# A change to a kernel

A Trainium2 kernel in raw Bass. Each change is traced through the code before it is run; then its result is given, and at the end why.

## The inputs

From the reference program:

~~~python
D_MODEL = 1024
BATCH = 1
SEQ = 512
DEPTH = 2
CHUNK = 128
RET_HEADS = 4
RET_QK_DIM = 128
RET_V_DIM = 256
RET_QK_WIDTH = RET_HEADS * RET_QK_DIM
RET_V_WIDTH = RET_HEADS * RET_V_DIM
GMLP_GROUPS = 4
GMLP_WIDTH = D_MODEL
GMLP_GROUP_DIM = GMLP_WIDTH // GMLP_GROUPS
POOL_WINDOWS = (2, 4, 8, 16)
POOL_GROUPS = 4
POOL_WIDTH = D_MODEL
POOL_GROUP_DIM = POOL_WIDTH // POOL_GROUPS
N_BRANCH = 3
BRANCH_WIDTH = D_MODEL
D_FF = 4 * D_MODEL
N_MOD = 6
ROPE_BASE = 10000.0
EPS = 1e-6
SPLITS = (RET_QK_WIDTH, RET_QK_WIDTH, RET_V_WIDTH, RET_V_WIDTH,
          GMLP_WIDTH, GMLP_WIDTH, POOL_WIDTH, N_BRANCH * D_MODEL)
D_IN = 2 * RET_QK_WIDTH + 2 * RET_V_WIDTH + 2 * GMLP_WIDTH + POOL_WIDTH + N_BRANCH * D_MODEL
N_A_LAYERS = DEPTH // 2
N_B_LAYERS = DEPTH - N_A_LAYERS
A_HEADS = 16
A_HEAD_DIM = D_MODEL // A_HEADS
A_QKV_WIDTH = 3 * A_HEADS * A_HEAD_DIM
Q_BLOCK = 128
B_GROUPS = ((128, 1), (512, 4), (2048, 16))
B_N_GROUPS = len(B_GROUPS)
B_HEADS_PER_GROUP = 8
def setup_inputs(seed=0):
    out = dict(first_inputs(seed))
    for name, value in second_inputs(seed + 1).items():
        if name != "x":
            out[name + "_2"] = value
    return out
def setup_inputs(seed=0):
    import zlib
    import numpy as np
    out = dict(_drawn_inputs(seed))
    spreads = {}
    factors = {'norm1': 4.821,
     'norm2': 3.449,
     'bs_gmlp': 2.72,
     'vnorm_gmlp': 8.0,
     'b_pool': 29.19,
     'kv_norm_g_2': 3.232,
     'ffn_conv_b_2': 2.869}
    for name, (base, spread) in spreads.items():
        noise = np.random.default_rng([zlib.crc32(name.encode()), seed]).standard_normal(out[name].shape)
        drawn = base * np.exp(spread * noise) if base else spread * noise
        out[name] = __import__('jax').numpy.asarray(drawn.astype(out[name].dtype))
    for name, factor in factors.items():
        out[name] = (out[name] * factor).astype(out[name].dtype)
    return out
~~~

## The kernel

This version passes the check below. Parts that the changes do not touch are left out, as marked.

~~~python
from contextlib import ExitStack, contextmanager
import numpy as np
import concourse.bass as bass
from concourse import mybir
F32 = mybir.dt.float32
F32R = mybir.dt.float32r
I32 = mybir.dt.int32
ACT = mybir.ActivationFunctionType
ALU = mybir.AluOpType
AX = mybir.AxisListType
P = 128
S = 512
D = 1024
KT = D // P
# ... lines 15 to 22 left out
RING = 4
# ... lines 24 to 43 left out
W_KV, W_MIX, W_FFN, W_FIN, W_FIN1, W_CW, W_CB, W_BF, W_ALL = 0, 8, 24, 40, 48, 56, 56 + 264, 56 + 352, 56 + 368
# ... lines 45 to 68 left out
def build(nc, stream, first, xT, cvec, pos, consts, decay, tables, vec1, ws, bs, vec2, wf, outT):
    with ExitStack() as ctx:
        def sb(name, shape, dt=F32):
            return ctx.enter_context(nc.sbuf_tensor(name, shape, dt))
        def sem(name):
            return ctx.enter_context(nc.semaphore(name))
# ... lines 75 to 84 left out
        with nc.sbuf_tensor("halved", [P, 3 * KT, S], F32R) as halved:
            pass
        act3 = sb("act3", [P, 3 * KT, S])
        halfB, halfA, halfM = halved[:, KT:2 * KT], halved[:, 0:KT], halved[:, 2 * KT:3 * KT]
        A, B, M = act3[:, 0:KT], act3[:, KT:2 * KT], act3[:, 2 * KT:3 * KT]
# ... lines 90 to 98 left out
        v2 = sb("v2", [P, W_ALL])
# ... lines 100 to 120 left out
        Mf = act3[:, 2 * KT:3 * KT].rearrange("p k s -> p (k s)")
# ... lines 122 to 129 left out
        sumH, sumL, root_sq = halved[:, 4], halved[:, 5], act3[:, 7]
        meanF = meanR[:].bitcast(F32)
        root_y = yF[:, 14 * S:16 * S].rearrange("p (a s) -> p a s", a=2)
# ... lines 133 to 139 left out
        out_A = lambda p: (act3[:, 17], act3[:, 16]) if p % 2 else (yF[:, S:2 * S], tab[:, 2560:3072])
# ... lines 141 to 157 left out
            at = (7 - p % 2 + KT * hp) * S
            return hF[:, at:at + S - P]
        score_bank = lambda h, j: (6, 7, 4 if h < 2 else 1, 6)[j]
        ROW_UNITS = ((0, 1), (2,), (3,))
        N_ROW_UNITS = A_HEADS // 2 * len(ROW_UNITS)
        row_cols = lambda it: slice(P, 3 * P) if it == 1 else slice(0, (it + 1) * P)
        A_BLOCKS = [(j, hp) for j in range(TT) for hp in range(2)]
        a_bank = lambda p, hp, j: 7 if p == j == 0 and hp else 3 * hp + min(j, 2)
        a_col = lambda j: 256 if j == 3 else 0
        wfraw = tab[:, 1792:1920]
        lf = tab[:, 1280:1664].rearrange("p (a b) -> p a b", a=6)
        distT, distR = dist[:, 0:S], dist[:, S:2 * S]
        def block_B(p, g, j):
            n = 12 * p + 4 * g + j
            return hF[:, n * 192:(n + 1) * 192] if n < 42 else st[:].rearrange("p a s -> p (a s)")[
                :, (n - 42) * 192:(n - 41) * 192]
        def values_into_B(first, n, g, j):
            v = block_B(first, g, j)
            return bass.AP(v.tensor, v.offset, [v.ap[0], (12 * 192, n), (128, 2), (1, 64)])
        def hi_B(n):
            return tabR[:, n] if n < 4 else scrR[:, (n - 4) * S:(n - 3) * S]
        def bias_B(hp, half):
            if hp and not half:
                return scr[:, 2 * S:2 * S + 256]
            at = 1152 + 512 * hp + 256 * (half - hp)
            return stF[:, at:at + 256]
        b_width = lambda u: S - P if u == 1 else S
        b_bank = lambda U: 2 * ((U + 1) % 2) if U else 4
        def probs_B(u, hp):
            at = (2 * u + hp) % 4 * S + (P if u == 1 else 0)
            return (tab if u >= 2 else yF)[:, at:at + b_width(u)]
        def summed_B(p, hp):
            at = (4 + 2 * (p % 2) + hp) * S
            return yF[:, at:at + S]
# ... lines 192 to 198 stand in the diff
        by_residue = lambda a: a.rearrange("p (b r) -> p r b", r=4)
        c_all = pb[:, 6:8]
        def first_at(n):
            if n < 8:
                return yF[:, n * TILE:(n + 1) * TILE]
            return act3[:, KT + 2 * (n - 8):KT + 2 * (n - 8) + 2].rearrange("p a s -> p (a s)")
        wfHL = scrR[:, 2 * S:2 * S + KT * 32].rearrange("p (k n) -> p k n", k=KT)
        midH, midL = halved[:, KT:2 * KT], halved[:, 2 * KT:3 * KT]
        gain2 = sb("gain2", [P, 8])
        stat2 = sb("stat2", [P, 16])
        r_first, r_resid = stat2[:, 0:4], stat2[:, 8:12]
        r_tok = stat[:, 8:12]
        mcol = sb("mcol", [P, 64])
        negc = sb("negc", [P, 64])
        landed = [sem(f"landed{s}") for s in range(RING)]
        first_in = [sem(f"first_in{n}") for n in range(N_FIRST)]
        shift_full = sem("shift_full")
        hi_ready = sem("hi_ready")
        lo_ready = sem("lo_ready")
        tile_done = sem("tile_done")
        half_full = sem("half_full")
        token_full = sem("token_full")
        bank_free = sem("bank_free")
        st_free = sem("st_free")
        setup_in = sem("setup_in")
        pos_in = sem("pos_in")
        vec_in = sem("vec_in")
        tab_in = sem("tab_in")
        ws_ready = sem("ws_ready")
        layer_done = sem("layer_done")
        c_act = sem("c_act")
        r_turned = sem("r_turned")
        c_in = sem("c_in")
        x_in = [sem(f"x_in{n}") for n in range(4)]
# ... lines 233 to 291 left out
        sT_summed = sem("sT_summed")
        sT_full = sem("sT_full")
        sT_exp = sem("sT_exp")
        sT_masked = sem("sT_masked")
        pv_full = sem("pv_full")
        pv_out = sem("pv_out")
        dist_in = sem("dist_in")
        b_hi = sem("b_hi")
        b_bias = sem("b_bias")
        b_row_full = sem("b_row_full")
        b_row_max = sem("b_row_max")
        b_max_full = sem("b_max_full")
        b_max = sem("b_max")
        b_max_row = sem("b_max_row")
        bT_full = sem("bT_full")
        bT_biased = sem("bT_biased")
        bT_exp = sem("bT_exp")
        b_pv_full = sem("b_pv_full")
        b_summed = sem("b_summed")
        b_total = sem("b_total")
        b_product = sem("b_product")
        b_y_hi = sem("b_y_hi")
        b_pv_out = sem("b_pv_out")
        second_mean = sem("second_mean")
        kv_rounded = sem("kv_rounded")
        r_copied = sem("r_copied")
        resid_full = sem("resid_full")
        resid_ready = sem("resid_ready")
        t_ready = sem("t_ready")
        u_ready = sem("u_ready")
        c_ready = sem("c_ready")
        product = sem("product")
        product_hi = sem("product_hi")
        conv_done = sem("conv_done")
# ... lines 326 to 331 stand in the diff
        b_row_bank = lambda c: 4 if c % 2 else 6
        B_MAX_AT = 40
        B_FIRST_AT = 46
        B_OPERANDS_AT = (0, 2, 5, 7)
        @block.sync
        def _(sp):
            freed = Count()
            def into_ring(n):
                sp.wait_ge(lo_ready, freed.next())
                sp.dma_start(raw[:, n % RING], stream[n]).then_inc(landed[n % RING], 16)
            def into_place(a, b):
                for m in range(a, b):
                    sp.dma_start(first_at(m), first[m]).then_inc(first_in[m], 16)
            sp.dma_start(cs[:, 0], cvec).then_inc(c_in, 16)
            sp.dma_start(scr[:, 0:S].bitcast(I32), pos).then_inc(pos_in, 16)
            sp.dma_start(cst[:, C_EDGE:C_ALL], consts[:, C_EDGE:C_ALL]).then_inc(freq_in, 16)
            sp.dma_start(cst[:, 0:C_FOLD], consts[:, 0:C_FOLD]).then_inc(setup_in, 16)
            for n in range(4):
                sp.dma_start(x[:, 2 * n:2 * n + 2], xT[:, 2 * n:2 * n + 2]).then_inc(x_in[n], 16)
            into_place(0, 3)
            into_ring(0)
            into_place(3, 4)
            into_ring(1)
            into_place(4, 6)
            into_ring(2)
            into_place(6, 8)
            into_ring(3)
            into_place(8, N_FIRST)
            sp.dma_start(cst[:, C_FOLD:C_EDGE], consts[:, C_FOLD:C_EDGE]).then_inc(fold_in, 16)
            early = 3 * RING
            for n in range(RING, early):
                into_ring(n)
                if n == early - 4:
                    sp.dma_start(tab[:, 0:2048], decay).then_inc(dec_in, 16)
            with repeat(sp, (TILES - early) // RING, {freed: RING}) as i:
                for s in range(RING):
                    sp.wait_ge(lo_ready, freed.next())
                    sp.dma_start(raw[:, s], stream[bass.ds(i * RING + (early + s), 1)].rearrange("a p c -> (a p) c")
# ... lines 370 to 376 stand in the diff
        def _(pool):
            pool.dma_start(v1[:], vec1).then_inc(vec1_in, 16)
            pool.dma_start(v2[:], vec2).then_inc(vec_in, 16)
            banks, layers, vecs, sq, osq, osr, lr = Count(4), Count(), Count(), Count(), Count(), Count(), Count()
            def sum_squares():
                pool.wait_ge(squared, sq.next())
                for k in range(1, KT - 2):
                    pool.wait_ge(squared, sq.next())
                    pool.tensor_tensor(A[:, 0], A[:, 0], A[:, k], ALU.add)
                    pool.drain()
                for k, c, full in ((KT - 2, HALF[0], 1), (KT - 2, HALF[1], 0), (KT - 1, HALF[1], 1)):
                    pool.wait_ge(squared, sq.next(2 if k == KT - 2 and not full else 1))
                    pool.tensor_tensor(A[:, 0, c], A[:, 0, c], A[:, k, c], ALU.add)
                    ins = pool.drain()
                    if full:
                        ins.then_inc(sq_sum, 1)
            def sum_last():
                pool.wait_ge(squared, sq.next())
                for k in range(1, KT - 3):
                    pool.wait_ge(squared, sq.next())
                    pool.tensor_tensor(A[:, 0], A[:, 0], A[:, k], ALU.add)
                    pool.drain()
                for half, c in enumerate(HALF):
                    for k in (KT - 3,) if half else (KT - 3, KT - 2):
                        pool.wait_ge(squared, sq.next(2 if half else 1))
                        pool.tensor_tensor(A[:, 0, c], A[:, 0, c], A[:, k, c], ALU.add)
                        ins = pool.drain()
                    ins.then_inc(sq_sum, 1)
            def sum_all(double=False, split=False):
                for k in range(KT):
                    pool.wait_ge(squared, sq.next(2 if double else 1))
                    if k:
                        pool.tensor_tensor(A[:, 0], A[:, 0], A[:, k], ALU.add)
                        if double:
                            pool.tensor_tensor(B[:, 0], B[:, 0], B[:, k], ALU.add)
                        pool.drain()
                if split:
                    pool.sem_inc(late_added, 1)
# ... lines 415 to 417 left out
                pool.sem_inc(sq_sum, 1)
# ... lines 419 to 427 left out
            for l in range(LAYERS):
# ... lines 429 to 432 left out
                pool.sem_inc(ws_seen, 1)
# ... lines 434 to 476 left out
            pool.wait_ge(bank_free, banks.next(12))
            for p in range(B_PAIRS):
                if p:
                    pool.wait_ge(b_row_max, 4 * p)
                for hp in range(2):
                    for g, (half, at) in enumerate(((0, 0), (1, 0), (1, P))):
                        w = 256 if g == 0 else P
                        h = C_SLOPE + 8 * g + 2 * p + hp
                        pool.tensor_scalar(bias_B(hp, half)[:, at:at + w],
                                           distR[:, half * 256 + at:half * 256 + at + w],
                                           cst[:, h:h + 1], None, ALU.mult)
                pool.drain().then_inc(b_bias, 1)
            pool.wait_ge(bT_exp, 1)
            pool.memset(yF[:, 2 * S:4 * S].rearrange("p (h s) -> p h s", h=2)[:, :, 0:P], 0.0)
            pool.drain()
            for p in range(B_PAIRS):
                if p >= 2:
                    pool.wait_ge(b_total, p - 1)
                for u in (1, 2):
                    for hp in range(2):
                        pool.wait_ge(bT_exp, 2 * (4 * p + u) + hp + 1)
                        total = summed_B(p, hp)
                        if u == 1:
                            first, second = (yF[:, (2 * n + hp) * S:(2 * n + hp + 1) * S] for n in range(2))
                            pool.tensor_tensor(total, first, second, ALU.add)
                        else:
                            natural = total.rearrange("p (b r) -> p b r", r=4)
                            part = probs_B(u, hp).rearrange("p (r b) -> p b r", r=4)
                            pool.tensor_tensor(natural, natural, part, ALU.add)
                        pool.drain().then_inc(b_summed, 1)
                if p >= 2:
                    pool.wait_ge(b_y_hi, p - 1)
                    pool.tensor_tensor(yBL[:, p - 2], out_B(p - 2)[1], yBH[:, p - 2].bitcast(F32), ALU.subtract)
                    pool.drain().then_inc(y_ready, 1)
# ... lines 511 to 516 stand in the diff
            h_k, y_k, half_k = Count(), Count(), Count()
            sq, rope, sc, vn, mix = (Count() for _ in range(5))
            qs = Count()
            on, ss, rs, squares, rounded = Count(1), Count(), Count(), Count(), Count()
            pe.sem_inc(tile_done, 4)
            pe.sem_inc(o_full, 1)
            def three(out, whi, wlo, ahi, alo, first, last):
                pe.matmul(out, whi, ahi, start=first, stop=False)
                pe.matmul(out, whi, alo, start=False, stop=False)
                return pe.matmul(out, wlo, ahi, start=False, stop=last)
            def tile_T(s, aH, aL, ks=KT, ready=None, ada=False, between={}):
                pe.wait_ge(lo_ready, tiles.next(5 if ada and s == 3 else 1))
                pe.wait_ge(bank_free, banks.next())
                for k in range(ks):
                    if k in between:
                        between[k]()
                    if ready is not None:
                        pe.wait_ge(ready[0], ready[1] + k + 1)
                    w = slice(k * P, (k + 1) * P)
                    ins = three(pb[:, s], hi[:, s, w], lo[:, s, w], aH[:, k], aL[:, k], k == 0, k == ks - 1)
                ins.then_inc(tile_done, 1)
            def first_T(aH, aL, ready, ks=KT, between={}):
                for k in range(ks):
                    if k in between:
                        between[k]()
                    w = slice(k * P, (k + 1) * P)
                    if ready[0] is h_ready:
                        pe.wait_ge(h_rounded, rounded.next())
                    else:
                        pe.wait_ge(ready[0], ready[1] + k + 1)
                    for s in range(3):
                        if k == 0:
                            pe.wait_ge(lo_ready, tiles.next())
                            pe.wait_ge(bank_free, banks.next())
                        pe.matmul(pb[:, s], hi[:, s, w], aH[:, k], start=k == 0, stop=False)
# ... lines 552 to 749 left out
            def last_tiles_halved(aH, aL):
                for s in (2, 3):
                    pe.wait_ge(lo_ready, tiles.next())
                    pe.wait_ge(bank_free, banks.next())
                    half_tile(s, s, aH, aL, HALF[0]).then_inc(half_full, 1)
                half_tile(2, 6, aH, aL, HALF[1], {3: lambda: half_sums(0)}).then_inc(tile_done, 1)
                half_spread(0)
                half_tile(3, 7, aH, aL, HALF[1]).then_inc(tile_done, 1)
            def final_mean(half):
                pe.wait_ge(sq_sum, ss.next())
                for k in (0, KT - 2, KT - 1) if half else (0, KT - 1):
                    if k:
                        pe.wait_ge(squared, squares.next((2 if k == KT - 2 else 1) if half else KT))
                    ins = pe.matmul(pb[:, 4 + half, HALF[0]], meanF.to_broadcast([P, P]), A[:, k, HALF[half]],
                                    start=k == 0, stop=k == KT - 1)
                ins.then_inc(summed, 1)
            def final_tiles(aH, aL, ks):
                for s in (1, 2, 3):
                    pe.wait_ge(lo_ready, tiles.next())
                    pe.wait_ge(bank_free, banks.next())
                    half_tile(s, s, aH, aL, HALF[0], ks=ks).then_inc(half_full, 1)
                pe.wait_ge(bank_free, banks.value(-1))
                half_tile(1, 0, aH, aL, HALF[1], {3: lambda: final_mean(0)}, ks).then_inc(tile_done, 1)
                half_tile(2, 6, aH, aL, HALF[1], ks=ks).then_inc(tile_done, 1)
                half_tile(3, 7, aH, aL, HALF[1], ks=ks).then_inc(tile_done, 1)
            def first_tiles_halved(h0):
                for half, c in enumerate(HALF):
# ... lines 777 to 833 left out
            for l in range(LAYERS):
# ... lines 835 to 843 left out
                v_tok = act3[:, KT:2 * KT].rearrange("p (j a) s -> p j (a s)", j=TT)
# ... lines 845 to 1015 left out
            for g in range(2):
                for s in range(RING):
                    pe.wait_ge(lo_ready, tiles.next())
                    for t in range(TT):
# ... lines 1020 to 1029 left out
                        elif s == RING - 1:
# ... lines 1031 to 1037 left out
                        if t % 2:
# ... lines 1039 to 1044 left out
                            elif u == N_ROW_UNITS + 2:
                                row_maxima()
            def scores_A(p):
# ... lines 1048 to 1061 left out
                for j in range(TT):
# ... lines 1063 to 1066 left out
                    elif j < 2:
# ... lines 1068 to 1073 left out
            def values_A(p):
# ... lines 1075 to 1077 left out
                elif p:
# ... lines 1079 to 1143 left out
            def scores_B(U):
                p, u = U // 4, U % 4
                g, w, at = max(0, u - 1), b_width(u), b_bank(U)
                q, k = act3[:, 4 * g + p], act3[:, 12 + 4 * g + p]
                if U in (1, 2):
                    pe.wait_ge(bank_free, banks.value(-2 * U))
                elif U:
# ... lines 1151 to 1185 left out
            for g in range(3):
                for s in range(RING):
                    pe.wait_ge(lo_ready, tiles.next())
                    for t in range(TT):
# ... lines 1190 to 1199 left out
                        elif s == RING - 1:
# ... lines 1201 to 1244 left out
        def _(act):
# ... lines 1246 to 1249 left out
            act.sem_inc(bank_free, 4)
            def tick(s, static=None, ada=False):
# ... lines 1252 to 1259 left out
                act.activation(hi[:, s], raw[:, s], ACT.Copy).then_inc(hi_ready, 1)
# ... lines 1261 to 1267 left out
            def to_st(s, scale=1.0, bias=0.0, func=ACT.Identity, bank=None):
                act.wait_ge(st_free, stf.next())
                b = s if bank is None else bank
                act.activation(st[:, s:s + 1], pb[:, b:b + 1], func, bias=bias, scale=scale).then_inc(bank_free, 1)
            def tiles_T(n, drain, uses_st=True, last=False, peel=False, ada=False, x_steps={}):
                def body(i, first=False):
                    for s in range(RING):
# ... lines 1275 to 1278 left out
                        elif s or not first:
# ... lines 1280 to 1303 left out
            def square(k):
                act.activation(act3[:, at(k)], x[:, at(k)], ACT.Square).then_inc(squared, 1)
            def root(a=0, b=4):
                act.wait_ge(summed, sums.next())
                act.activation(stat[:, 8 + a:8 + b], pb[:, 4, a:b], ACT.Sqrt, bias=epsc, scale=1.0 / D).then_inc(rooted, 1)
            xa, hs = Count(), Count()
            def to_x_halved(shift, peel=False):
# ... lines 1311 to 1313 left out
                def rounded(half, k):
                    c = HALF[half]
# ... lines 1316 to 1323 left out
                square_of(KT - 2, HALF[0])
                square_of(KT - 1, HALF[0])
                root(0, 2)
                tick(3)
                square_of(KT - 2, HALF[1])
                for k in range(4):
                    rounded(0, k)
                square_of(KT - 1, HALF[1])
# ... lines 1332 to 1341 left out
            def to_late(dst, gain, double=False, second=None):
                def work(k):
                    act.wait_ge(x_added, xa.next())
                    act.activation(dst[:, k], x[:, k], ACT.Identity, bias=0.0, scale=gain[:, k:k + 1]).then_inc(h_rounded, 1)
                    square(k)
                    if double:
                        act.activation(B[:, k], x[:, k], ACT.Square, scale=v2[:, W_FIN1 + k:W_FIN1 + k + 1]).then_inc(squared, 1)
                    if second is not None:
                        act.activation(yH[:, k], x[:, k], ACT.Identity, bias=0.0, scale=second[:, k:k + 1]
# ... lines 1351 to 1353 left out
            def wide_rows():
                tick(0)
                act.wait_ge(late_added, la.next())
                act.activation(sumH, A[:, 0], ACT.Copy).then_inc(late_rounded, 1)
                act.wait_ge(summed, sums.next())
                act.activation(rows, pb[:, 5], ACT.Abs_reciprocal_sqrt, bias=epsc, scale=-2.0)
# ... lines 1360 to 1370 left out
            def late_rows(double=False):
# ... lines 1372 to 1377 left out
                act.activation(rows, pb[:, 5], ACT.Copy).then_inc(r_copied, 1)
            def round_h(shift=None, tick_at=None):
                for k in range(KT):
                    if k == tick_at:
                        tick(0)
                    act.wait_ge(h_scaled, hs.next())
                    act.activation(hH[:, k], st[:, k % 4], ACT.Identity, bias=0.0 if shift is None else shift[:, k:k + 1]
                                   ).then_inc(h_rounded, 1)
            act.wait_ge(c_in, 16)
            act.activation(cs[:, 1], cs[:, 0], ACT.Silu).then_inc(c_act, 1)
            for k in range(KT):
                if k % 2 == 0:
                    act.wait_ge(x_in[k // 2], 16)
                square(k)
            act.wait_ge(freq_in, 16)
            act.activation(cs[:, 2, 0:1], epsc, ACT.Sqrt)
            act.wait_ge(trig_arg, 1)
            act.activation(cosT, sinT, ACT.Abs)
            root()
            def first_hi(s):
                split.next()
                act.wait_ge(landed[s], land[s].next(16))
                act.activation(hi[:, s], raw[:, s], ACT.Copy).then_inc(hi_ready, 1)
            first_hi(0)
            for k in range(KT):
                act.wait_ge(xr_ready, k + 1)
                act.wait_ge(mod_ready, k + 1)
                scale, shift = geff[:, k:k + 1], mod[:, k:k + 1]
                act.activation(hH[:, k], A[:, k], ACT.Identity, bias=shift, scale=scale).then_inc(h_rounded, 1)
                if k == KT - 1:
                    continue
                if k >= 4:
                    act.wait_ge(h_pool, k - 3)
                act.activation(st[:, k % 4], A[:, k], ACT.Identity, bias=shift, scale=scale)
                act.drain().then_inc(h_full, 1)
                if k < RING - 1:
# ... lines 1414 to 1419 stand in the diff
                def drain(i, s):
                    to_st(s, func=ACT.Identity if s % 2 else ACT.Sigmoid)
                tiles_T(16, drain, ada=ada)
            of, means, oa = Count(1), Count(), Count()
            for l in range(LAYERS):
                def drain_to(first, func):
                    def drain(i, s):
                        act.activation(act3[:, at(i * RING + s + first), :], pb[:, s:s + 1], func
                                       ).then_inc(bank_free, 1)
                    return drain
                def drain_tok(first, func):
                    def drain(i, t):
                        act.activation(act3[:, bass.ds(i + first + 2 * t, 1), :], pb[:, t:t + 1], func
                                       ).then_inc(bank_free, 1)
                    return drain
                tiles_T(8, lambda i, s: None, uses_st=False, peel=True)
                tiles_N(2, drain_tok(8, ACT.Copy))
                def head_out(h):
                    for e in range(2):
                        o = pb[:, 2 + 2 * (h % 2) + e]
                        act.wait_ge(o_full, of.next())
                        act.activation(A[:, h + 4 * e], o, ACT.Copy)
                        act.activation(Osq[h % 2][:, e * S:(e + 1) * S], o, ACT.Square, scale=R_V ** -0.5
                                       ).then_inc(osq_ready, 1)
                def root_of(h):
                    act.wait_ge(summed, sums.next())
                    if h >= 2:
                        act.wait_ge(o_normed, 1 + 8 * l + 2 * (h - 1))
                    act.activation(r_head(h), pb[:, mean_bank(h)], ACT.Abs_reciprocal_sqrt, bias=epsc)
                    act.drain()
                    act.activation(rr_head(h), r_head(h), ACT.Square).then_inc(rooted, 1)
                def rounded_sum(h):
                    act.wait_ge(osq_added, oa.next())
                    act.activation(sqH(h), Osq[h % 2][:, 0:S], ACT.Copy).then_inc(osq_rounded, 1)
# ... lines 1454 to 1472 left out
                for n in range(KT):
# ... lines 1474 to 1477 left out
                    act.activation(A[:, n], pb[:, s], ACT.Copy).then_inc(bank_free, 1)
                pairs()
                for g in range(4):
                    tick(g)
                    act.wait_ge(tile_done, done.next())
                    for e in range(2):
                        n = 2 * g + e
                        to_st(n % 4, scale=v1[:, span(l * V_ALL + (V_PS + n), 1)], bias=bpps[:, n:n + 1])
# ... lines 1486 to 1498 left out
            def conv_ffn(layer):
                wide_rows()
                first = 0
                for j, n in enumerate(SLABS):
# ... lines 1503 to 1508 left out
                    for i in range(2 * n):
# ... lines 1510 to 1516 left out
                        w, b = (v2[:, a + layer * k * UP + ch:a + layer * k * UP + ch + 1] for a, k in (
                            (W_CW + 2 * UP, 3), (W_CB, 1)))
                        act.wait_ge(u_ready, us.next())
                        act.activation(A[:, s], st[:, s], ACT.Identity, scale=w, bias=b).then_inc(c_ready, 1)
                        if i % 2 == 0 and m:
                            act.wait_ge(product, pr.next())
                            act.activation(midH[:, m - 1], A[:, 2 * (m - 1) % RING], ACT.Copy).then_inc(product_hi, 1)
# ... lines 1524 to 1529 left out
            def split_hi(first):
                for n in range(8):
# ... lines 1532 to 1536 left out
                    act.activation(halved[:, first + n], st[:, s], ACT.Copy).then_inc(qk_hi, 1)
            split_hi(0)
            act.wait_ge(f_full, 1)
            act.activation(zT[0:32], pb[0:32, 4], ACT.Copy).then_inc(zT_ready, 1)
# ... lines 1541 to 1543 left out
            act.activation(lf[:, 2], lf[:, 1], ACT.Exp, scale=-1.0)
# ... lines 1545 to 1548 left out
            for g in range(2):
                for s in range(RING):
                    tick(s)
                if g:
                    act.wait_ge(max_full, 1)
                    for a in (0, 64):
                        act.activation(mRow[a:a + 16], pb[0:16, 7], ACT.Copy, scale=-1.0).then_inc(max_row, 1)
                    done.next(RING)
                for t in range(2 if g else TT):
# ... lines 1558 to 1562 left out
                    act.activation(values_into(4 * g, 4, t), src, ACT.Identity, bias=0.0, scale=r_tok[:, t:t + 1])
# ... lines 1564 to 1572 left out
            def values_out_A(p):
# ... lines 1574 to 1577 left out
                act.activation(o, pb[:, pv_bank(p, 0)], ACT.Copy).then_inc(pv_out, 1)
                act.wait_ge(pv_full, 2 * p + 2)
                act.activation(l, pb[:, pv_bank(p, 1)], ACT.Copy).then_inc(pv_out, 1)
# ... lines 1581 to 1586 left out
            late_tiles(to_late(yH, v2[:, W_FFN:W_FFN + 8]), ACT.Abs_reciprocal_sqrt)
            conv_ffn(0)
            late_tiles(to_late(hH, v2[:, W_MIX + 8:W_MIX + 16], second=v2[:, W_KV:W_KV + 8]))
            late_rows()
            act.activation(scr[:, S:2 * S].rearrange("p (r b) -> p r b", r=4), by_residue(pb[:, 5]), ACT.Copy
                           ).then_inc(r_turned, 1)
            tiles_T(24, lambda i, s: None, uses_st=False, peel=True)
            def max_rows():
                act.wait_ge(b_max, 1)
                for a in (0, 64):
                    act.activation(cRow[a:a + 8], pb[0:8, 6], ACT.Copy, scale=-1.0).then_inc(b_max_row, 1)
                    act.activation(mRow[a:a + 8].rearrange("p (r b) -> p r b", r=4), by_residue(pb[0:8, 6]), ACT.Copy,
                                   scale=-1.0).then_inc(b_max_row, 1)
            def operands(p):
# ... lines 1601 to 1605 left out
                for n in range(6):
                    act.activation(hi_B(n), act3[:, 12 * (n // 3) + 4 * (n % 3) + p], ACT.Copy)
                act.drain().then_inc(b_hi, 1)
            for g in range(3):
# ... lines 1610 to 1616 left out
                for t in range(TT):
# ... lines 1618 to 1620 left out
                    act.activation(values_into_B(0, 3, g, t), src[:, 0:3], ACT.Identity, bias=0.0, scale=r)
                    act.activation(values_into_B(3, 1, g, t), src[:, 3:4], ACT.Identity, bias=0.0, scale=r)
# ... lines 1623 to 1634 left out
            def values_out_B(p):
# ... lines 1636 to 1638 left out
                act.activation(out_B(p)[0], pb[:, 4 + 2 * (p % 2)], ACT.Copy).then_inc(b_pv_out, 2)
            def total_out_B(p):
                act.wait_ge(b_total, p + 1)
                act.activation(out_B(p)[1], pb[:, 5 + 2 * (p % 2)], ACT.Copy).then_inc(b_pv_out, 2)
            def rounded_B(p):
                act.wait_ge(b_product, p + 1)
                act.activation(yBH[:, p], out_B(p)[1], ACT.Copy).then_inc(b_y_hi, 1)
            for U in range(B_UNITS):
                exps_B(U)
                if U >= 5 and U % 4 == 1:
                    values_out_B(U // 4 - 1)
                    total_out_B(U // 4 - 1)
                    if U >= 9:
                        rounded_B(U // 4 - 2)
            values_out_B(B_PAIRS - 1)
            total_out_B(B_PAIRS - 1)
            act.activation(cs[:, 2, 0:1], epsc, ACT.Abs_reciprocal_sqrt)
            work = to_late(yH, v2[:, W_FFN + 8:W_FFN + 16])
            tick(0)
            for s in range(RING):
                done.next()
                if s + 1 < RING:
                    tick(s + 1)
                for n in (2 * s, 2 * s + 1):
                    work(n)
            conv_ffn(1)
            def final_square(k, c):
                act.wait_ge(x_added, xa.next())
                act.activation(A[:, k, c], x[:, k, c], ACT.Square).then_inc(squared, 1)
            def final_root(half):
                c = HALF[half]
                act.wait_ge(summed, sums.next())
                act.activation(root_y[:, 0, c], pb[:, 4 + half, HALF[0]], ACT.Abs_reciprocal_sqrt, bias=epsc, scale=-2.0)
                act.drain()
                act.activation(root_y[:, 1, c], root_y[:, 0, c], ACT.Square).then_inc(rooted, 1)
            act.activation(cs[:, 2, 0:1], epsc, ACT.Abs_reciprocal_sqrt)
            for n in range(KT - 3):
                tick(n % RING, TILES - KT + n)
                if n:
                    final_square(n - 1, slice(0, S))
            final_square(KT - 4, slice(0, S))
            for half, c in enumerate(HALF):
# ... lines 1681 to 1686 stand in the diff
            land = [Count() for _ in range(RING)]
            lands = lambda n: {c: 16 * n for c in land}
            done = Count(4)
            ring = {split: RING, drained: RING, done: RING, **lands(1)}
            dve.sem_inc(lo_ready, 4)
            dve.sem_inc(st_free, 4)
            dve.sem_inc(o_normed, 1)
            def ada_sum(s, m):
                w = raw[:, s].rearrange("p (a e) -> p a e", a=2)
                dve.tensor_tensor_reduce(w, w, c_all, 1.0, 0.0, ALU.mult, ALU.add, m).then_inc(lo_ready, 1)
            four = stat[:, 0:4]
            def take(i, m):
                dve.drain()
                dve.tensor_copy(mod[:, bass.ds(i * RING + m, RING)], four)
                dve.drain()
            def tick(s, static=None, ada=None, width=TILE):
                s = (s + AHEAD) % RING
                if static is not None and static + AHEAD >= TILES:
                    return
                at_land = land[s].next(16)
                if ada is not None:
                    dve.wait_ge(landed[s], at_land)
                    ada_sum(s, ada)
                    return
                dve.wait_ge(hi_ready, split.next())
                dve.tensor_tensor(lo[:, s, 0:width], raw[:, s, 0:width], hi[:, s, 0:width].bitcast(F32), ALU.subtract
                                  ).then_inc(lo_ready, 1)
            rf = Count()
            def bodies(n, body, last=False, steps=None):
                if last:
                    for i in range(n):
                        body(i)
                else:
                    with repeat(dve, n, steps or ring) as i:
# ... lines 1721 to 1724 left out
            def tiles_T(n, work, last=False, peel=False, ada=None, from_bank=False):
                def body(i, first=False):
                    for s in range(RING):
# ... lines 1728 to 1734 left out
                        elif s or not first:
# ... lines 1736 to 1739 left out
                        elif from_bank:
# ... lines 1741 to 1766 left out
            def newton(bank, y, v, t, scale):
                dve.wait_ge(rooted, roots.next())
                if scale is None:
                    v = bank
                else:
                    dve.tensor_scalar(v, bank, scale, EPS, ALU.mult, ALU.add)
# ... lines 1773 to 1804 left out
            def kv_rest(k):
                g = W_KV + k
                dve.wait_ge(kv_rounded, kvs.next())
                dve.scalar_tensor_tensor(yL[:, k], x[:, k], v2[:, g:g + 1], yH[:, k].bitcast(F32), ALU.mult,
# ... lines 1809 to 1825 left out
            def rstd():
                newton(pb[:, 4, 0:4], stat[:, 8:12], stat[:, 12:16], stat[:, 4:8], 1.0 / D)
                dve.sem_inc(rs_ready, 1)
            def add_halved(gate, gain, shift, peel=False):
# ... lines 1830 to 1832 left out
                def rstd_of(half):
                    a, b = 2 * half, 2 * half + 2
                    newton(pb[:, 4, a:b], stat[:, 8 + a:8 + b], stat[:, 12 + a:12 + b], stat[:, 4 + a:4 + b], 1.0 / D)
                    dve.sem_inc(rs_ready, 1)
                def scaled(half, k):
                    c = HALF[half]
                    dve.scalar_tensor_tensor(st[:, k % 4, c], x[:, k, c], gain[:, k:k + 1], pb[:, 5 + half, HALF[0]],
                                             ALU.mult, ALU.mult).then_inc(h_scaled, 1)
                def rest(half, k):
                    c = HALF[half]
# ... lines 1843 to 1852 left out
                for n in (KT - 2, KT - 1):
                    dve.wait_ge(half_full, halves_in.next())
                    add(n, n % RING, HALF[0]).then_inc(bank_free, 1)
# ... lines 1856 to 1858 left out
                add(KT - 2, 6, HALF[1])
# ... lines 1860 to 1864 left out
                for k in range(KT):
                    if k == 2:
                        dve.wait_ge(tile_done, done.next())
                        add(KT - 1, 7, HALF[1])
# ... lines 1869 to 1896 left out
            dve.sem_inc(mix_free, 2)
# ... lines 1898 to 1917 left out
            dve.sem_inc(layer_done, 1)
# ... lines 1919 to 1925 left out
            dve.sem_inc(half_squares, 1)
# ... lines 1927 to 1929 left out
            dve.sem_inc(half_squares, 1)
# ... lines 1931 to 1991 left out
            def merge(i, s, first):
# ... lines 1993 to 1996 left out
                if first:
                    dve.tensor_tensor(act3[:, n], g, b, ALU.mult)
                else:
                    dve.tensor_tensor(b, g, b, ALU.mult)
                    dve.drain()
                    dve.tensor_tensor(act3[:, n], act3[:, n], b, ALU.add)
# ... lines 2003 to 2019 left out
            for l in range(LAYERS):
# ... lines 2021 to 2031 left out
                for n in range(2 * R_HEADS):
                    if l and n:
                        tick(n % RING)
                    elif l == 0 and n + 1 < 2 * R_HEADS:
# ... lines 2036 to 2069 left out
                def y_ret(i, s):
                    o = act3[:, bass.ds(i * 2 + 4 * (s % 2) + s // 2, 1), :]
# ... lines 2072 to 2075 left out
                    dve.sem_inc(st_free, 1)
                tiles_T(8, y_ret)
                dve.wait_ge(c_spread, l + 2)
                dve.sem_inc(c_seen, 1)
# ... lines 2080 to 2083 left out
                for t in range(TT):
                    vt = act3[:, 8 + 2 * t:10 + 2 * t].rearrange("p a s -> p (a s)")
# ... lines 2086 to 2100 left out
                for t in range(TT):
                    vt = act3[:, 8 + 2 * t:10 + 2 * t].rearrange("p a s -> p (a s)")
# ... lines 2103 to 2145 left out
                for g in range(4):
                    tick(g, width=TILE if g else S)
                    done.next()
                    for e in range(2):
# ... lines 2150 to 2152 left out
                        dve.sem_inc(st_free, 1)
                def last_branch(i, s):
                    if s % 2:
# ... lines 2156 to 2158 left out
                        dve.tensor_tensor(b, M[:, n], b, ALU.add)
# ... lines 2160 to 2164 left out
                        dve.sem_inc(st_free, 2)
# ... lines 2166 to 2169 left out
                def hidden(i, s):
# ... lines 2171 to 2175 left out
                        dve.sem_inc(st_free, 1)
# ... lines 2177 to 2180 left out
                if l < LAYERS - 1:
                    first_vectors(l + 1)
                    add_halved(40, geff, mod[:, 0:8])
                    dve.sem_inc(layer_done, 1)
                else:
                    dve.tensor_tensor(gain2[:], v2[:, W_FIN1:W_FIN1 + 8], v2[:, W_MIX:W_MIX + 8], ALU.mult)
                    dve.drain().then_inc(gain_ready, 1)
                    late_tiles(lambda k: late_rest(k, hH, hL, gain2), gate=40)
                    dve.sem_inc(layer_done, 1)
            gt, cr, ph = Count(), Count(), Count()
            def conv_ffn(layer):
# ... lines 2192 to 2197 left out
                for j, n in enumerate(SLABS):
# ... lines 2199 to 2204 left out
                    for i in range(2 * n):
# ... lines 2206 to 2221 left out
                        w = [v2[:, a:a + 1] for a in (W_CW + (layer * 3 + k) * UP + ch for k in range(2))]
# ... lines 2223 to 2257 left out
            def tiles_split(scale, hi_at, dst):
# ... lines 2259 to 2261 left out
                for n in range(8):
# ... lines 2263 to 2267 left out
                    dve.scalar_tensor_tensor(st[:, s], pb[:, s], scale, rows, ALU.mult, ALU.mult).then_inc(bank_free, 1)
# ... lines 2269 to 2271 left out
                    if hi_at == 0:
                        dve.scalar_tensor_tensor(x[:, n], x[:, n], v2[:, W_FIN1 + n:W_FIN1 + n + 1], pb[:, 6], ALU.mult,
# ... lines 2274 to 2278 left out
            for t in range(TT):
                dve.scalar_tensor_tensor(lf[:, 0, t * 16:(t + 1) * 16], pb[:, 7, t * 16:(t + 1) * 16], r_tok[:, t:t + 1],
                                         v2[:, W_BF:W_BF + 16], ALU.mult, ALU.add)
# ... lines 2282 to 2328 left out
            dve.sem_inc(bank_free, 2)
# ... lines 2330 to 2337 left out
            late_tiles(lambda k: late_rest(k, yH, yL, v2[:, W_FFN:W_FFN + 8]))
            conv_ffn(0)
            late_tiles(lambda k: late_rest(k, hH, hL, v2[:, W_MIX + 8:W_MIX + 16]))
# ... lines 2341 to 2343 left out
            for n in range(24):
                s, scale = n % RING, 0.125 if n < 12 else 1.0
# ... lines 2346 to 2349 left out
                if n % 12 < 4:
                    dve.scalar_tensor_tensor(act3[:, n], pb[:, s], scale, rows, ALU.mult, ALU.mult).then_inc(bank_free, 1)
                else:
                    dve.scalar_tensor_tensor(act3[:, n].rearrange("p (r b) -> p r b", r=4), by_residue(pb[:, s]), scale,
# ... lines 2354 to 2425 left out
            for s in range(RING):
# ... lines 2427 to 2429 left out
                    dve.tensor_tensor(x[:, n], pb[:, n], x[:, n], ALU.add).then_inc(bank_free, 1)
                    dve.drain().then_inc(x_added, 1)
                if s + 1 < RING:
                    tick(s + 1)
                for n in ((), (0, 1), (), range(2, KT))[s]:
                    late_rest(n, yH, yL, v2[:, W_FFN + 8:W_FFN + 16])
            tick(0)
            conv_ffn(1)
            def last_add(n, bank, c):
                ins = dve.tensor_tensor(x[:, n, c], pb[:, bank, c], x[:, n, c], ALU.add)
                dve.drain().then_inc(x_added, 1)
                return ins
            def final_rstd(half):
                r, rr = root_y[:, 0, HALF[half]], root_y[:, 1, HALF[half]]
                dve.wait_ge(rooted, roots.next())
                dve.scalar_tensor_tensor(rr, pb[:, 4 + half, HALF[0]], -0.5 * EPS, rr, ALU.add, ALU.mult)
                dve.drain()
                dve.scalar_tensor_tensor(rr, rr, 1.5, r, ALU.add, ALU.mult)
                dve.drain()
            def scaled_out(half, a, b):
                c = HALF[half]
                for k in range(a, b):
                    dve.scalar_tensor_tensor(act3[:, k, c], x[:, k, c], v2[:, W_FIN + k:W_FIN + k + 1], root_y[:, 1, c],
                                             ALU.mult, ALU.mult).then_inc(out_ready, 1)
            for n in range(KT - 3):
                tick(n % RING, TILES - KT + n)
                dve.wait_ge(tile_done, done.next())
                last_add(n, n % RING, slice(0, S)).then_inc(bank_free, 1)
            for n in (KT - 3, KT - 2, KT - 1):
                dve.wait_ge(half_full, halves_in.next())
                last_add(n, n % RING, HALF[0])
            final_rstd(0)
            for n, bank, a, b in ((KT - 3, 0, 0, 3), (KT - 2, 6, 3, 5), (KT - 1, 7, 5, KT)):
                dve.wait_ge(tile_done, done.next())
# ... lines 2464 to 2470 stand in the diff
    i, j = np.arange(P)[:, None], np.arange(P)[None]
    c[:, C_ID:C_ID + P] = i == j
    c[:, C_FOLD:C_FOLD + 16] = i % 16 == np.arange(16)[None]
    c[:, C_ONES:C_ONES + P] = 1
    c[:, C_CAUSAL:C_CAUSAL + P] = np.where(j > i, f(NEG), f(0))
    for g in range(4):
        w = 2 ** (g + 1)
        c[:, C_EDGE + 16 * g:C_EDGE + 16 * g + 16] = w / np.minimum(np.arange(1, 17), w)
    half = P // 2
    freq = f(10000.0) ** (-np.arange(half, dtype=f) / f(half))
    c[:, C_FREQ] = np.concatenate([freq, freq])
    c[:, C_SIGN] = np.where(np.arange(P) < half, 1, -1)
    c[:, C_EPS] = EPS
    c[:, C_HALFPI] = np.pi / 2
    c[:, C_SLOPE:C_SLOPE + 24] = np.exp2(-8.0 * np.arange(1, 25) / 24)
    log_gamma = np.log1p(-np.power(2.0, -5.0 - np.arange(R_HEADS)))
    rel = np.arange(S)[None] - i
    decay = np.stack([np.where(rel >= 0, np.exp(lg * np.maximum(rel, 0)), 0) for lg in log_gamma], 1).astype(f)
    t = np.zeros((P, 3 * S), f)
    q, b = np.arange(P)[None] - i, np.arange(256)[None] - P
    t[:, 0:P] = np.where(q >= 0, -q, NEG)
    t[:, P:2 * P] = np.where(q <= 0, -q - P, NEG)
    t[:, 2 * P:3 * P] = np.where(q >= 0, -4 * q, NEG)
    t[:, 3 * P:4 * P] = np.where((q >= 0) & (q % 4 == 0), -4 * q, NEG)
    t[:, S:S + 256] = np.where((i >= b) & (i - b <= P), b - i, NEG)
    t[:, S + 256:S + 384] = np.where(q <= 0, 4 * q, NEG)
    t[:, S + 384:S + 512] = np.where((q <= 0) & (q % 4 == 0), 4 * q, NEG)
    t[:, 2 * S:3 * S] = np.arange(S)[None] >= i
    return c, decay.reshape(P, 2048), t
def tiles_t(w):
    k, c = w.shape
    t = w.reshape(k // P, P, c // P, P).transpose(2, 1, 0, 3).reshape(c // P, P, k)
    return np.pad(t, ((0, 0), (0, 0), (0, TILE - k))) if k < TILE else t
def tiles_n(w):
# ... lines 2505 to 2572 left out
~~~

## The check

Each version is built for the chip and then run in the instruction-level simulator with its race detector on. The run must end, and the outputs must be finite and agree with the reference within bounds. A version can fail by a data race, a semaphore race, a deadlock, NaN or inf, wrong values, a read of memory that it has not written, or a refusal by the build. The simulator fills memory that was never written with NaN and refuses most reads of bytes that still belong to an earlier tile.

## Change 1, to the kernel above

~~~diff
--- before.py
+++ after.py
@@ -192,7 +192,8 @@
         def out_B(p):
             at = 8 + 2 * (p % 2)
             return yF[:, at * S:(at + 1) * S], yF[:, (at + 1) * S:(at + 2) * S]
-        OUTS = [(0, n, 2) for n in range(0, KT, 2)] + [(1, n, 2) for n in range(0, KT - 2, 2)] + [(1, KT - 2, 1), (1, KT - 1, 1)]
+        POOL_OUTS = (2, 3)
+        OUTS = [(0, n, 2) for n in range(0, KT, 2)] + [(1, n, 2) for n in (0, 2, 4)] + [(1, KT - 2, 1), (1, KT - 1, 1)]
         HALF = (slice(0, S // 2), slice(S // 2, S))
         B_PAIRS, B_UNITS = 4, 16
         yBH, yBL = halved[:, 12:16], halved[:, 16:20]
@@ -326,6 +327,9 @@
         gated = sem("gated")
         gain_ready = sem("gain_ready")
         out_ready = sem("out_ready")
+        out_gained = sem("out_gained")
+        out_rstd = sem("out_rstd")
+        out_pool = sem("out_pool")
         out_done = sem("out_done")
         block = ctx.enter_context(nc.Block())
         B_ITEMS_AT = {4 + 10 * p + c: (p, c) for p in range(B_PAIRS) for c in (0, 2)}
@@ -370,7 +374,10 @@
                                  ).then_inc(landed[s], 16)
             for half, n, size in OUTS:
                 c = HALF[half]
-                sp.wait_ge(out_ready, KT * half + n + size)
+                if half and n in POOL_OUTS:
+                    sp.wait_ge(out_pool, len(POOL_OUTS))
+                else:
+                    sp.wait_ge(out_ready, KT * half + n + size - (len(POOL_OUTS) if half and n > POOL_OUTS[0] else 0))
                 sp.dma_start(outT[:, n:n + size, c], act3[:, n:n + size, c]).then_inc(out_done, 16)
             sp.wait_ge(out_done, 16 * len(OUTS))
         @block.gpsimd
@@ -511,6 +518,11 @@
             banks.next(12)
             sum_all(split=True)
             sum_last()
+            c = HALF[1]
+            pool.wait_ge(out_gained, len(POOL_OUTS))
+            pool.wait_ge(out_rstd, 1)
+            for k in POOL_OUTS:
+                pool.tensor_tensor(act3[:, k, c], act3[:, k, c], root_y[:, 1, c], ALU.mult).then_inc(out_pool, 1)
         @block.tensor
         def _(pe):
             tiles, banks = Count(4), Count()
@@ -1414,6 +1426,7 @@
                     first_hi(k + 1)
                 elif k == RING - 1:
                     act.activation(sinT, sinT, ACT.Sin).then_inc(trig, 1)
+                elif k == RING:
                     act.activation(cosT, cosT, ACT.Sin, scale=-1.0, bias=cst[:, C_HALFPI:C_HALFPI + 1]
                                    ).then_inc(trig, 1)
             def pairs(ada=False):
@@ -1681,6 +1694,10 @@
                 for k in (KT - 3, KT - 2, KT - 1):
                     final_square(k, c)
                 final_root(half)
+                if half == 0:
+                    for k in POOL_OUTS:
+                        act.activation(act3[:, k, HALF[1]], x[:, k, HALF[1]], ACT.Copy, scale=v2[:, W_FIN + k:W_FIN + k + 1]
+                                       ).then_inc(out_gained, 1)
         @block.vector
         def _(dve):
             split, drained = Count(), Count(4)
@@ -2464,7 +2481,9 @@
                 last_add(n, bank, HALF[1])
                 scaled_out(0, a, b)
             final_rstd(1)
-            scaled_out(1, 0, KT)
+            dve.sem_inc(out_rstd, 1)
+            scaled_out(1, 0, POOL_OUTS[0])
+            scaled_out(1, POOL_OUTS[-1] + 1, KT)
 def constants():
     f = np.float32
     c = np.zeros((P, C_ALL), f)
~~~

### Trace

1. The diff, hunk by hunk.
- `POOL_OUTS = (2, 3)` is new, and `OUTS` for half 1 is spelled `(0, 2, 4)` plus the two single columns.
- Three semaphores are added: `out_gained`, `out_rstd`, `out_pool`.
- SP waits on `out_pool` for the half 1 pair starting at 2, and on lowered `out_ready` values after it.
- Pool appends two in-place multiplies on `act3[:, 2:4, 256:512]` by `root_y[:, 1, 256:512]`.
- ACT moves the second `Sin` (`cosT`) from trip k=3 to trip k=4.
- ACT appends two `Copy` activations after `final_root(0)`, from `x` with `v2` as scale, into `act3[:, 2 or 3, 256:512]`.
- DVE increments `out_rstd` and scales k = 0, 1 and 4..7 in half 1.

2. Output list. `range(0, KT - 2, 2)` with KT=8 is 0, 2, 4, so `OUTS` is unchanged: 4 + 3 + 2 = 9 entries. The last wait of 16 * 9 = 144 matches nine DMAs of 16.

3. Do the `out_ready` values name the right columns? Half 0 gives increments 1..8 through `scaled_out(0, ...)` with ranges 0..3, 3..5, 5..8. Half 1 gives k=0 → 9, k=1 → 10, k=4 → 11, 5 → 12, 6 → 13, 7 → 14. SP waits: n=0 needs 8+0+2 = 10; n=4 needs 8+4+2-2 = 12; n=6 needs 8+6+1-2 = 13; n=7 needs 14. Each wait equals the count after its last column, and the maximum of 14 is reached.

4. The pair n=2 waits `out_pool` 2. Pool makes exactly two increments, each attached to its multiply. Can SP start after one? No, the wait needs both, and an attached increment fires on completion.

5. New ACT write against old readers of the same bytes. `A` is `act3[:, 0:KT]`, so A[:, 2] and A[:, 3] hold squares, which `sum_last` reads at full width in `for k in range(1, KT - 3)`, k = 1..4. Does ACT overwrite half 1 of them too early? Pool drains after each of these, then runs half 0 of k=5 and 6 and puts `sq_sum` on the last drain. PE's `final_mean(0)` waits for `sq_sum`, its last matmul increments `summed`, and `final_root(0)` does `act.wait_ge(summed, sums.next())` before the new copies. The full-width Pool reads are therefore complete. PE itself reads only k = 0, 6, 7 of `A`, never 2 or 3.

6. Does Pool's half 1 pass touch columns 2 or 3? With `half` 1 it runs `(KT - 3, KT - 2)` or `(KT - 3,)`: the conditional is `(KT - 3,) if half else (KT - 3, KT - 2)`, so k=5 only. PE adds 6 and 7 by itself. No overlap with the ACT copies running meanwhile.

7. Other aliases. `halved` is released before `act3` is allocated, and the views are used as if they share bytes. `midH` and `midL` are slabs 8..23, which the final matmuls read. `sumH` and `sumL` are slabs 4 and 5. Slabs 2 and 3 were temporaries of `conv_ffn`; the squares already replaced them before this point, so the copies come later than all of that on ACT's own path.

8. Source of the copies: `x[:, 2, 256:512]` and `x[:, 3, 256:512]`. DVE's `last_add(n, ..., slice(0, S))` writes full width for n = 0..4, drains, then increments `x_added`; ACT waited for those in `final_square(2, ...)` and `final_square(3, ...)`. Later DVE adds write n = 5..7 only. `v2` columns W_FIN + 2 and + 3 are the same ones `scaled_out` used, loaded at the start by Pool. No wait of ACT's own on `vec_in` is printed, but ACT already reads `v2` in `to_late` and `conv_ffn`.

9. Half 0 output DMAs read `act3[:, n:n+size, 0:256]` and DVE's `scaled_out(0, ...)` writes the same half. The copies and Pool's products are at 256:512, so they are disjoint.

10. Legality of the copies. `Copy` with a `[P, 1]` scale is not seen elsewhere in the printed lines, which pair pointer scales with `Identity` or `Square`. The Trainium skill's ScalarE page describes scale as an immediate or a per-partition pointer operand and says copy is in every table set. `Copy` gets its own operand handling, for which no prohibition is stated; this is a residual build doubt. Identity of result: x * gain, then * r, is the order DVE used. No table change to an unlisted function arises.

11. Pool's multiply. Both inputs and the output are SBUF fp32, [128, 256]; no PSUM. Each in-place product reads ACT's value after `out_gained` 2, which needs both activations complete. `root_y[:, 1, c]` is finished by `final_rstd(1)`, whose last step is `dve.drain()`, and the new `dve.sem_inc(out_rstd, 1)` follows that drain. Without the drain this trailing increment would be unsafe; the drain empties the engine first. DVE afterwards only reads `root_y`, and writes slabs 0, 1, 4..7.

12. Cycle check at the end. ACT's copies wait for nothing new. Pool's new waits stand after all its `sq_sum` increments, so PE and ACT can finish half 1 before Pool is needed. DVE does not wait for Pool, and SP's wait for `out_pool` stops no one. No cycle.

13. Moved `Sin`. The chain is now `if k < RING - 1`, `elif k == RING - 1` (k=3, `sinT`), `elif k == RING` (k=4, `cosT`). The `continue` hits only k=7, so trip 4 reaches its branch and `trig` still totals 2. `cosT` holds the Abs result written before `root()`, and the sine in place does not touch it. Could someone wait for `trig` 2 before giving trip 4 its `xr_ready` 5, `mod_ready` 5 or `h_pool` 1? The waits on `trig` and the producers of those are in left-out lines; nothing printed closes that loop. Whether anything reuses `cosT` bytes between trips is likewise unprinted.

14. Space: three semaphores and no buffer. The printed and hidden declarations suggest a total below the 256 on the core, of which some are reserved, though it cannot be formed exactly. The name `c` in Pool's body is assigned after the helpers, which bind their own `c` in loops.

15. Weighing. No fault follows from the printed lines. The riskiest new access is ACT's overwrite of A[:, 2:4] in half 1, closed by `act.wait_ge(summed, sums.next())` behind the drained `sq_sum`. What remains is a hidden `trig` wait, which would mean a hang, and `Copy` with a pointer scale, which would mean a refusal. The version is expected to pass.

Verdict before the run: it passes the check (chance of passing: 84 in 100).

### Result

The version passed the check.

## Why change 1 passed

A near version failed with a data race:

~~~text
RaceCondition: Single-core race (core 0)
WRITE(act3) without proper synchronization with prior op READ(halved) which is PE instruction #14700, but this WRITE is only synchronized with PE instructions through #14689.
Prior Instruction I-11797 :  PE Matmult out=[dt.float32@pb_set+3328:[[4096, 128], [1, 256]]] in=[dt.float32r@halved_set+8448:[[12288, 128], [1, 256]], dt.float32r@hi_set+2048:[[4096, 128], [1, 128]]] start_tensor_calc=False stop_tensor_calc=False tile_size=(128, 128) tile_position=(0, 0) 
[cut]
~~~

From that version to this one (the hunks that bear on the fault; 2 others are left out):

~~~diff
--- before.py
+++ after.py
@@ -193,6 +193,6 @@
             at = 8 + 2 * (p % 2)
             return yF[:, at * S:(at + 1) * S], yF[:, (at + 1) * S:(at + 2) * S]
-        POOL_OUTS = 2
-        OUTS = [(0, n, 2) for n in range(0, KT, 2)] + [(1, n, 2) for n in (2, 0, 4)] + [(1, KT - 2, 1), (1, KT - 1, 1)]
+        POOL_OUTS = (2, 3)
+        OUTS = [(0, n, 2) for n in range(0, KT, 2)] + [(1, n, 2) for n in (0, 2, 4)] + [(1, KT - 2, 1), (1, KT - 1, 1)]
         HALF = (slice(0, S // 2), slice(S // 2, S))
         B_PAIRS, B_UNITS = 4, 16
@@ -520,8 +520,8 @@
             sum_last()
             c = HALF[1]
-            pool.wait_ge(out_gained, POOL_OUTS)
+            pool.wait_ge(out_gained, len(POOL_OUTS))
             pool.wait_ge(out_rstd, 1)
-            for k in range(POOL_OUTS):
-                pool.tensor_tensor(act3[:, k, c], M[:, k, c], root_y[:, 1, c], ALU.mult).then_inc(out_pool, 1)
+            for k in POOL_OUTS:
+                pool.tensor_tensor(act3[:, k, c], act3[:, k, c], root_y[:, 1, c], ALU.mult).then_inc(out_pool, 1)
         @block.tensor
         def _(pe):
@@ -1696,6 +1696,6 @@
                 final_root(half)
                 if half == 0:
-                    for k in range(POOL_OUTS):
-                        act.activation(M[:, k, HALF[1]], x[:, k, HALF[1]], ACT.Copy, scale=v2[:, W_FIN + k:W_FIN + k + 1]
+                    for k in POOL_OUTS:
+                        act.activation(act3[:, k, HALF[1]], x[:, k, HALF[1]], ACT.Copy, scale=v2[:, W_FIN + k:W_FIN + k + 1]
                                        ).then_inc(out_gained, 1)
         @block.vector
~~~

The change could most easily have broken at ACT's early write into `act3` after `final_root(0)`, while the rest of the tail still runs. Here it writes slabs 2 and 3, columns 256:512. Pool's `sum_last` reads those squares at full width, and drains before the `sq_sum` increment. PE's `final_mean(0)` waits for that increment, and `act.wait_ge(summed, sums.next())` holds ACT until its last matmul. PE reads only slabs 0, 6 and 7 of `A` for the means.

That same wait does not cover PE's later matmuls. The near version wrote `M[:, k, HALF[1]]`, slabs 16 and 17. The message names a read at `halved_set+8448`, which is 16 * 512 + 256, so slab 16, second half, or `midL[:, 0]`. Its output at 3328 = 6 * 512 + 256 and its weights at `hi_set+2048` fit `half_tile(2, 6, aH, aL, HALF[1], ks=ks)`, issued after `final_mean(0)`. The WRITE was ordered only through PE #14689, and the read is #14700. `halved` and `act3` share bytes, so it races. The deciding line is the destination `act3[:, k, HALF[1]]` with `POOL_OUTS = (2, 3)`, outside slabs 8 to 23. The rule, that a write needs an order after the last reader of its bytes, comes from the message and the code.

On a chip. No chip run of this version is shown, and a pass in the simulator leaves that open.

The trace in hindsight. The forecast was right. Step 5 decided it, with step 7 keeping slabs 8..23 apart from the new destination. The `out_ready` values 10, 12, 13 and 14, nine DMAs and 144 recount correctly. The pass settles step 10's doubt about `Copy` with a pointer scale for this build and simulator only, and step 13's doubt about a hidden `trig` wait for the simulated run. Steps 13 and 14 rested partly on left-out lines.

To carry over. When an engine is given early work that overwrites a buffer in a kernel's tail, check that the semaphore it waited on covers the last reader of those bytes under every aliased name; a wait met by an earlier matmul does not cover matmuls issued after it.
